# A change to a kernel

A Trainium2 kernel in Tile for eight cores. Each change is traced through the code before it is run; then its result is given, and at the end why.

## The inputs

From the reference program:

~~~python
D_MODEL = 1024
BATCH = 1
SEQ = 512
DEPTH = 2
N_MIXERS = 2
N_HGRN_LAYERS = (DEPTH + 1) // 2
N_ATTN_LAYERS = DEPTH // 2
HGRN_EXPAND = 128
HGRN_HEADS = D_MODEL // HGRN_EXPAND
HGRN_HEAD_K = HGRN_EXPAND
HGRN_HEAD_V = D_MODEL // HGRN_HEADS
HGRN_CHUNK = 32
ATTN_HEAD_DIM = 64
ATTN_HEADS = D_MODEL // (2 * ATTN_HEAD_DIM)
ATTN_BLOCK = 128
ROPE_THETA = 10000.0
MOE_GROUPS = 4
MOE_EXPERTS_PER_GROUP = 8
MOE_EXPERTS = MOE_GROUPS * MOE_EXPERTS_PER_GROUP
MOE_TOP_K = 2
MOE_FF = D_MODEL // 2
MOE_BLOCK = 256
DEEPNORM_ALPHA = (2 * DEPTH) ** 0.25
DEEPNORM_BETA = (8 * DEPTH) ** -0.25
NORM_EPS = 1e-5
kernel_name = "hybrid_hgrn2_diffattn_hmoe_deepnorm"
_drawn_inputs = setup_float32
def setup_float32(seed: int = 0) -> dict:
    key = jax.random.key(0)
    ks = jax.random.split(key, 24)
    D, F, E = D_MODEL, MOE_FF, MOE_EXPERTS
    nrm = lambda k, shape, s: jax.random.normal(k, shape, jnp.float32) * s
    hgrn_w_in = nrm(ks[6], (N_HGRN_LAYERS, D, 4 * D), D ** -0.5)
    hgrn_w_in = hgrn_w_in.at[:, :, 2 * D:3 * D].multiply(DEEPNORM_BETA)
    attn_w_in = nrm(ks[10], (N_ATTN_LAYERS, D, 3 * D), D ** -0.5)
    attn_w_in = attn_w_in.at[:, :, 2 * D:].multiply(DEEPNORM_BETA)
    return {
        "x": nrm(ks[0], (BATCH, SEQ, D), 1.0),
        "c": nrm(ks[1], (BATCH, D), 1.0),
        "ada_w": nrm(ks[2], (DEPTH, D, 6 * D), 0.5 * D ** -0.5),
        "ada_b": nrm(ks[3], (DEPTH, 6 * D), 0.02),
        "ln_g": 1.0 + nrm(ks[4], (DEPTH, 2, D), 0.02),
        "ln_b": nrm(ks[5], (DEPTH, 2, D), 0.02),
        "hgrn_w_in": hgrn_w_in,
        "hgrn_w_out": nrm(ks[7], (N_HGRN_LAYERS, D, D), DEEPNORM_BETA * D ** -0.5),
        "hgrn_lb": nrm(ks[8], (N_HGRN_LAYERS, HGRN_HEADS * HGRN_HEAD_K), 0.5),
        "hgrn_norm_w": 1.0 + nrm(ks[9], (N_HGRN_LAYERS, HGRN_HEAD_V), 0.02),
        "attn_w_in": attn_w_in,
        "attn_w_out": nrm(ks[11], (N_ATTN_LAYERS, D, D), DEEPNORM_BETA * D ** -0.5),
        "attn_lambda": nrm(ks[12], (N_ATTN_LAYERS, 4, ATTN_HEAD_DIM), 0.1),
        "attn_subln_w": 1.0 + nrm(ks[13], (N_ATTN_LAYERS, 2 * ATTN_HEAD_DIM), 0.02),
        "router_g_w": nrm(ks[14], (DEPTH, D, MOE_GROUPS), D ** -0.5),
        "router_g_b": nrm(ks[15], (DEPTH, MOE_GROUPS), 0.01),
        "router_e_w": nrm(ks[16], (DEPTH, D, E), D ** -0.5),
        "router_e_b": nrm(ks[17], (DEPTH, E), 0.01),
        "moe_w1": nrm(ks[18], (DEPTH, E, D, F), D ** -0.5),
        "moe_w3": nrm(ks[19], (DEPTH, E, D, F), D ** -0.5),
        "moe_w2": nrm(ks[20], (DEPTH, E, F, D), DEEPNORM_BETA * F ** -0.5),
    }
def setup_float32(seed=0):
    import zlib
    import numpy as np
    out = dict(_drawn_inputs(seed))
    spreads = {}
    factors = {'ada_b': 4.767,
     'hgrn_norm_w': 146.846,
     'attn_lambda': 8.0,
     'attn_subln_w': 110.116,
     'router_g_b': 198.155,
     'router_e_b': 168.593}
    for name, (base, spread) in spreads.items():
        noise = np.random.default_rng([zlib.crc32(name.encode()), seed]).standard_normal(out[name].shape)
        drawn = base * np.exp(spread * noise) if base else spread * noise
        out[name] = __import__('jax').numpy.asarray(drawn.astype(out[name].dtype))
    for name, factor in factors.items():
        out[name] = (out[name] * factor).astype(out[name].dtype)
    return out
def setup_inputs():
    return {k: jnp.asarray(v).astype(jnp.bfloat16) for k, v in setup_float32(0).items()}
~~~

## The kernel

This version passes the check below. Parts that the changes do not touch are left out, as marked.

~~~python
import math
import numpy as np
import ml_dtypes
from concourse import mybir
import concourse.bass as bass
from concourse.dve_ops import TENSOR_MUL_SAT
from concourse.kernels.custom_comms.mesh import tile_mesh_allgather_device, tile_mesh_alltoall_device
AF = mybir.ActivationFunctionType
ALU = mybir.AluOpType
AX = mybir.AxisListType
# ... lines 11 to 16 stand in the diff
BIG = 3.0e38
LINIT = 0.8 - 0.6 * math.exp(-0.3)
LEVELS = (1, 2, 4, 8, 16, 32, 64)
LNEXP = "natural_log_exp_and_others"
def input_shard_spec():
    A = ("core_a", "core_b", "hbm")
    F4 = ("core_a", "core_b")
    return {"c": (None, A), "ada_w": (None, A, None),
            "moe_w1": (None, None, None, F4), "moe_w3": (None, None, None, F4),
            "moe_w2": (None, None, F4, None)}
def _consts():
    parts, off = [], {}
    pos = 0
    def add(name, a):
        nonlocal pos
        a = np.asarray(a, np.float32)
        off[name] = (pos, a.shape[1])
        pos += a.shape[1]
        parts.append(a)
    add("ident", np.eye(128))
    add("ones", np.ones((128, 128)))
# ... lines 38 to 44 left out
    add("tri", t[:, None] < t[None, :])
# ... lines 46 to 56 left out
    return np.concatenate(parts, 1).astype(ml_dtypes.bfloat16), off
# ... lines 58 to 61 left out
def _body(tc, ins, outs):
    nc = tc.nc
    V, S_, T, GP = nc.vector, nc.scalar, nc.tensor, nc.gpsimd
    cnp, coff = _consts()
    NC0 = 256
    cdram = nc.inline_tensor(cnp, name="consts")
    p_ = np.arange(128)[:, None]
    slot_np = (64 * (p_ // 16) + p_ % 16 + 16 * np.arange(4)[None, :] + 1).astype(np.float32)
    sdram = nc.inline_tensor(slot_np, name="slots")
    with tc.sbuf_pool(name="sb", bufs=1) as sb, tc.sbuf_pool(name="ex", bufs=4) as ex:
        pid = nc.partition_id()
        consts = sb.tile([128, cnp.shape[1]], BF, name="consts_sb")
        def C(name):
            o, n = coff[name]
            return consts[:, o:o + n]
        ident = C("ident")
# ... lines 78 to 84 stand in the diff
        vA = sb.tile([128, 66], F32, name="vA")
        vK = sb.tile([128, 2, 4, 8], F32, name="vK")
        wrb = [sb.tile([128, 8, 40], BF, name="wrb%d" % i) for i in range(2)]
        rb = [sb.tile([64, 40], BF, name="rb%d" % i) for i in range(2)]
        lp = sb.tile([128, 256], BF, name="lp")
        for i in range(2):
            GP.memset(wrb[i][:, :, 4:8], 0.0)
            GP.memset(rb[i][:, 4:8], -3.0e38)
        slotid = sb.tile([128, 4], F32, name="slotid")
        xoA = sb.tile([128, 8, 64], F32, name="xoA", tag="xoA", bufs=2)
        awin = sb.tile([128, 8, 3, 128], BF, name="awin")
        og = sb.tile([128, 512], BF, name="og", tag="og")
        PT = sb.tile([128, 4, 512], BF, name="PT", tag="PT")
        vKb = sb.tile([128, 2, 4, 8], BF, name="vKb")
# ... lines 99 to 107 left out
        def bc(v, n=64):
            return v.unsqueeze(2).to_broadcast([128, 8, n])
        ewt = {}
        eslice = bass.ds
# ... lines 112 to 116 left out
        stage = sb.tile([128, 512, 8], BF, name="stage")
# ... lines 118 to 127 left out
        def load_up(i, g):
            h4 = (pid & 1) * 4
            w1 = ex.tile([128, 4, 8, 128], BF, name="w1")
            w3 = ex.tile([128, 4, 8, 128], BF, name="w3")
            w2 = ex.tile([128, 4, 1024], BF, name="w2")
            ewt[i, g] = (w1, w3, w2)
            for a in range(0, 4, 2):
                e = bass.ds(h4 + (g * 8 + a), 2)
                pdma(w1[:, a:a + 2, :, :].rearrange("p e k f -> p e (k f)"), ins["moe_w1"][i, e, :, :].rearrange("e (p k) f -> p e (k f)", p=128), w1[0:1, a, 0, 0:1])
                pdma(w3[:, a:a + 2, :, :].rearrange("p e k f -> p e (k f)"), ins["moe_w3"][i, e, :, :].rearrange("e (p k) f -> p e (k f)", p=128), w3[0:1, a, 0, 0:1])
        def load_down(i, g):
            h4 = (pid & 1) * 4
            w2 = ewt[i, g][2]
            for a in range(0, 4, 2):
                e = bass.ds(h4 + (g * 8 + a), 2)
                pdma(w2[:, a:a + 2, :], ins["moe_w2"][i, e, :, :].rearrange("e f d -> f e d"), w2[0:1, a, 0:1])
        def warm(ps, n, tag="warm"):
            wp = ps.tile([128, 256], F32, name="warm", tag=tag)
            for _ in range(n):
                T.matmul(wp[:], ident, consts[:, 0:256], start=True, stop=True)
        with tc.sbuf_pool(name="hpo", bufs=1) as ho:
# ... lines 149 to 152 left out
            with tc.sbuf_pool(name="ip", bufs=1) as ip:
# ... lines 154 to 175 left out
                def modpart(mps, lhs, out):
# ... lines 177 to 181 left out
                    S_.copy(hi[:, :n], p[:, :n, 0])
# ... lines 183 to 185 left out
                def alt(i, a, off):
                    v = aw[i, a][:, off:off + 1024].rearrange("r (p k) -> r k p", k=8)
# ... lines 188 to 190 left out
                tile_mesh_allgather_device(tc, mAall[:], mA[:], "R p f -> S p R f", replica_groups=G)
                GP.memset(stage[:], 0.0)
                for s in (1, 0, 2, 3):
                    if s == 1:
                        gate(mA[0:1, 0:1])
                    nc.sync.dma_start(out=win[:, :, s, :], in_=ins["hgrn_w_in"][0, :, bass.ds(pid * 128 + s * 1024, 128)].rearrange("(k p) f -> p k f", p=128))
# ... lines 197 to 218 left out
                for q in range(4):
                    for h in range(2):
                        p = ps.tile([128, 4, 128], BF, name="xtp", tag="xtp", bufs=2)
                        for a in range(4):
                            dt = h * 4 + a
                            T.transpose(p[:, a, :], x_sb[:, q, dt * 128:(dt + 1) * 128], ident)
                        if h:
                            V.tensor_copy(xT[:, 4:8, q * 128:(q + 1) * 128], p[:])
                        else:
                            S_.copy(xT[:, 0:4, q * 128:(q + 1) * 128], p[:])
                vB = sb.tile([128, 96], F32, name="vB")
                pv2 = ps.tile([128, 96], BF, name="pv2", tag="pv")
                T.transpose(pv2[:], vecB[:], ident[0:96, 0:96])
                V.tensor_copy(vB[:], pv2[:])
                V.tensor_reduce(mod[:, 0:16], mAall[:].rearrange("p r f -> p f r"), axis=AX.X, op=ALU.add)
                V.tensor_tensor(mod[:, 0:16], mod[:, 0:16], vB[:, 0:16], op=ALU.add)
                V.tensor_scalar(mod[:, 8:16], mod[:, 8:16], 1.0, None, op0=ALU.add)
                for dt in range(8):
                    if dt % 3 == 2:
                        S_.activation(hT[:, dt, :], xT[:, dt, :], AF.Identity, bias=mod[:, dt:dt + 1], scale=mod[:, 8 + dt:9 + dt])
# ... lines 239 to 250 left out
                S_.activation(KK[:], zp[:], AF.Sigmoid, scale=-1.0)
                V.tensor_scalar(xoA[:], xT[:, :, bass.ds(pid * 64, 64)], ALPHA, None, op0=ALU.mult)
                qp = proj(0)
                qb = ho.tile([128, 512], BF, name="qb", tag="qb")
                S_.copy(qb[:], qp[:])
# ... lines 256 to 262 left out
                S_.copy(vb[:], vp[:])
# ... lines 264 to 266 left out
                    sl = slice(q * 128, (q + 1) * 128)
                    T.matmul(pd[:, q, :], KK[:, sl], qb[:, sl], start=True, stop=True)
                ad = ho.tile([128, 4, 128], BF, name="ad", tag="ad")
                V.tensor_tensor(ad[:], pd[:], ident.unsqueeze(1).to_broadcast([128, 4, 128]), op=ALU.mult)
                pv = ps.tile([128, 66], BF, name="pv", tag="pv")
                T.transpose(pv[:], vecA[:], ident[0:66, 0:66])
                S_.copy(vA[:], pv[:])
                gp_ = proj(3)
                gs = ho.tile([128, 512], F32, name="gs", tag="gs")
                S_.activation(gs[:], gp_[:], AF.Sigmoid)
                S_.preload_act_table_set(LNEXP)
                gw = ho.tile([128, 512], F32, name="gw", tag="gw")
                V.scalar_tensor_tensor(gw[:], gp_[:], vA[:, 64:65], gs[:], op0=ALU.mult, op1=ALU.mult)
                mB0 = ho.tile([128, 48], F32, name="mB0")
# ... lines 281 to 287 stand in the diff
                    else:
                        V.tensor_reduce(mBs[:, 48:112], mB1all[:].rearrange("p r f -> p f r"), axis=AX.X, op=ALU.add)
                def finish_mod_p(i):
                    for dst, so, n in (((16, 0, 16), (32, 24, 16)), ((48, 48, 16), (64, 64, 16), (80, 88, 16)))[i]:
                        GP.tensor_tensor(mod[:, dst:dst + n], mBs[:, so:so + n], vB[:, dst:dst + n], op=ALU.add)
                    for o in ((32,), (56, 80))[i]:
                        GP.tensor_scalar(mod[:, o:o + 8], mod[:, o:o + 8], 1.0, None, op0=ALU.add)
                    GP.tensor_copy(vK[:, i], vKb[:, i])
                    for c, so in (((0, 16), (1, 40)), ((0, 80), (1, 104)))[i]:
                        GP.tensor_tensor(modK[:, i, c, :], mBs[:, so:so + 8], vK[:, i, c, :], op=ALU.add)
                    GP.tensor_scalar(modK[:, i, 1, :], modK[:, i, 1, :], 1.0, None, op0=ALU.add)
            Ks, Wp, cs, bb = [], [], [], []
            def combine(a, b, sc, sh, nm):
                A = sb.tile([128, 8], F32, name=nm + "A")
                B = sb.tile([128, 8], F32, name=nm + "B")
                GP.tensor_tensor(A[:], a, sc, op=ALU.mult)
                GP.tensor_tensor(B[:], b, sc, op=ALU.mult)
                GP.tensor_tensor(B[:], B[:], sh, op=ALU.add)
                return A, B
            def combineA(a, b, nm):
                A = sb.tile([128, 8], F32, name=nm + "A")
                B = sb.tile([128, 8], F32, name=nm + "B")
                GP.tensor_scalar(A[:], a, ALPHA, None, op0=ALU.mult)
                GP.tensor_scalar(B[:], b, ALPHA, None, op0=ALU.mult)
                return A, B
            wfs, prs, Bs = {}, {}, {}
            def router_prep_p(i):
                KA, KB = combine(vK[:, i, 2, :], vK[:, i, 3, :], modK[:, i, 1, :], modK[:, i, 0, :], "k%d" % i)
                A, B = combine(LNG(i, 0), LNB(i, 0), M(i, 4), M(i, 3), "s%d" % i)
                Ks.append((KA, KB))
                wf = sb.tile([128, 8, 40], F32, name="wf", tag="wf")
                GP.tensor_copy(wf[:], wrb[i][:])
                W = sb.tile([128, 8, 40], F32, name="Wp%d" % i)
                GP.tensor_tensor(W[:], wf[:], A[:].unsqueeze(2).to_broadcast([128, 8, 40]), op=ALU.mult)
                Wp.append(W)
                wfs[i], Bs[i] = wf, B
            def router_prep_t(ps, i):
# ... lines 325 to 327 left out
                for k in range(8):
                    T.matmul(pr_[:, 1, :], B[:, k:k + 1].to_broadcast([128, 64]), wf[:, k, :], start=(k == 0), stop=(k == 7))
# ... lines 330 to 339 left out
            if True:
# ... lines 341 to 346 left out
                load_up(0, 0)
                nc.sync.dma_start(out=lp[:], in_=ins["attn_lambda"][0:1, :, :].rearrange("o a b -> o (a b)").partition_broadcast(128))
                if True:
                    for q in range(4):
                        T.matmul(oT[:, q * 128:(q + 1) * 128], vb[:, q, :], ad[:, q, :], start=(q == 0), stop=False, skip_group_check=True)
                    for h in LEVELS:
                        if h == 4:
                            modpart(ps, std(0, 1) + alt(0, 1, 1024), mB0[:, 0:24])
                        if h == 8:
                            modpart(ps, std(0, 2) + alt(0, 2, 0), mB0[:, 24:48])
                            b0 = tc.collective(replica_groups=G, shared_outs=[mB0all[:]], sems=1)
                            c0 = b0.__enter__()
                            bcast_ag(c0, 0, mB0all[:], mB0[:], "R p f -> S p R f")
# ... lines 360 to 367 left out
                        V.tensor_tensor(al[:], pl[:], C("m%d" % h).unsqueeze(1).to_broadcast([128, 4, 64]), op=ALU.mult)
                        for q in range(4):
                            T.matmul(OV[:, q, :, 1, :], vb[:, q, :], al[:, q, :], start=False, stop=False, skip_group_check=True)
# ... lines 371 to 374 left out
                        V.tensor_tensor(Q2, Q2, FV[:, :, 0].unsqueeze(2).to_broadcast([128, nb, h]), op=ALU.mult)
                        GP.tensor_tensor(K2, K2, FV[:, :, 1].unsqueeze(2).to_broadcast([128, nb, h]), op=ALU.mult)
# ... lines 377 to 383 left out
                    S_.copy(a1[:], p1[:])
                    for a, (i, j) in enumerate(((1, 0), (3, 2))):
                        T.matmul(oT[:, i * 128:(i + 1) * 128], vb[:, j, :], a1[:, a, :], start=False, stop=False, skip_group_check=True)
# ... lines 387 to 392 left out
                    S_.copy(a2[:], p2[:])
                    for j in range(2):
                        T.matmul(oT[:, 256:512], vb[:, j, :], a2[:, j, :], start=False, stop=(j == 1), skip_group_check=True)
# ... lines 396 to 403 left out
                    for hh in range(2):
# ... lines 405 to 407 left out
                        T.matmul(ss[:], ones, sq[:, hs], start=True, stop=True)
                        sss.append(ss)
                    router_prep_t(ps, 0)
                    for hh in range(2):
                        hs = slice(hh * 256, hh * 256 + 256)
                        S_.activation(rs[:, hs], sss[hh][:], AF.Ln, bias=epsT[:], scale=1.0 / 128)
                        S_.activation(rs[:, hs], rs[:, hs], AF.Exp, scale=-0.5)
# ... lines 415 to 422 left out
                def outproj(i, og, wo, xoA, r, nwarm):
                    oall = sb.tile([128, 8, 64], BF, name="oall", tag="oall")
                    so = [oall[:]] + ([mB1all[:]] if i == 0 else [])
                    with tc.collective(replica_groups=G, shared_outs=so, sems=len(so)) as cc:
                        inc = cc.remote_dma_broadcast_einops(oall[:], og[:].rearrange("p (s f) -> p s f", s=8), remote_sem=cc.sems[0], rearrange="R p S f -> S p R f")
                        if i == 0:
                            bcast_ag(cc, 1, mB1all[:], mB1[:], "R p f -> S p R f")
                        cc.wait_inc(cc.sems[0], inc, acquire=[oall[:]])
                        if i == 0:
                            cc.wait_inc(cc.sems[1], 16, acquire=[mB1all[:]])
                    if i == 0:
                        gate(oall[0:1, 0, 0:1])
                        load_down(0, 0)
                    with tc.psum_pool(name="psC", bufs=1) as ps:
                        warm(ps, nwarm)
                        for dt in range(8):
# ... lines 439 to 441 left out
                            V.scalar_tensor_tensor(r[:, dt, :], yp[:, 0:64], M(i, 2)[:, dt:dt + 1], xoA[:, dt, :], op0=ALU.mult, op1=ALU.add)
                outproj(0, og, wout[0], xoA, r, 3)
                X1 = [combineA(LNG(i, 0), LNB(i, 0), "x1%d" % i) for i in range(2)]
                X2 = combineA(LNG(0, 1), LNB(0, 1), "x2")
        def ln_rows(ps, r, W=None):
# ... lines 447 to 454 left out
            for k in range(8):
                T.matmul(st[:, 36:37], rbf[:, k, :], ones[:, 0:1], start=(k == 0), stop=(k == 7))
            for k in range(8):
                T.matmul(st[:, 37:38], sqb[:, k, :], ones[:, 0:1], start=(k == 0), stop=(k == 7))
            for k in range(8):
                T.transpose(tr[:, k * 128:(k + 1) * 128], rbf[:, k, :], ident)
            if W is not None:
# ... lines 462 to 467 left out
            mu, m2, va, rs, nm = (sm[:, j:j + 1] for j in range(5))
            V.tensor_scalar(mu, st[:, 36:37], 1.0 / 1024, None, op0=ALU.mult)
            V.tensor_tensor(m2, mu, mu, op=ALU.mult)
            V.scalar_tensor_tensor(va, st[:, 37:38], 1.0 / 1024, m2, op0=ALU.mult, op1=ALU.subtract)
            V.tensor_scalar(va, va, 0.0, EPS, op0=ALU.max, op1=ALU.add)
            S_.activation(rs, va, AF.Ln)
            S_.activation(rs, rs, AF.Exp, scale=-0.5)
            V.scalar_tensor_tensor(nm, mu, -1.0, rs, op0=ALU.mult, op1=ALU.mult)
            return tr, st2, mu, rs, nm
        def send_rows(tr, mu, rs, nm, zall):
            zr = norm_rows(tr, mu, rs, nm)
            tile_mesh_allgather_device(tc, zall[:], zr[:], "R (q p) f -> S (R p) q f", sizes={"q": 4}, replica_groups=G)
        def norm_rows(tr, mu, rs, nm):
            zr = sb.tile([64, 1024], BF, name="zr", tag="zr")
            S_.activation(zr[:, 0:512], tr[:, 0:512], AF.Identity, bias=nm, scale=rs)
            V.tensor_scalar(zr[:, 512:1024], tr[:, 512:1024], mu, rs, op0=ALU.subtract, op1=ALU.mult)
            return zr
# ... lines 485 to 493 stand in the diff
                    zinc = bcast_ag(cc, 0, zall[:], zr[:], "R (q p) f -> S (R p) q f", sizes={"q": 4})
                    L = sb.tile([64, 40], F32, name="L", tag="L")
                    t_ = sb.tile([64, 40], F32, name="t_", tag="t_")
                    V.scalar_tensor_tensor(t_[:], cs[i][:], nm, bb[i][:], op0=ALU.mult, op1=ALU.add)
                    V.scalar_tensor_tensor(L[:], lg[:, 0:40], rs, t_[:], op0=ALU.mult, op1=ALU.add)
                    gx = sb.tile([64, 8], F32, name="gx", tag="gx")
                    gi = sb.tile([64, 8], mybir.dt.uint32, name="gi", tag="gi")
                    V.max(gx[:], L[:, 0:8])
                    V.max_index(gi[:], gx[:], L[:, 0:8])
                    gif = sb.tile([64, 1], F32, name="gif", tag="gif")
# ... lines 504 to 509 stand in the diff
                    gsum = sb.tile([64, 1], F32, name="gsum", tag="gsum")
                    S_.activation(ge[:], L[:, 0:4], AF.Exp, bias=gn[:], accum_out=gsum[:])
                    es = sb.tile([64, 4, 8], F32, name="es", tag="es")
                    V.tensor_tensor(es[:], L[:, 8:40].rearrange("p (g c) -> p g c", g=4), goh[:].unsqueeze(2).to_broadcast([64, 4, 8]), op=ALU.mult)
                    el = sb.tile([64, 8], F32, name="el", tag="el")
                    V.tensor_reduce(el[:], es[:].rearrange("p g c -> p c g"), axis=AX.X, op=ALU.add)
                    top = sb.tile([64, 8], F32, name="top", tag="top")
                    V.max(top[:], el[:])
                    tn = sb.tile([64, 1], F32, name="tn", tag="tn")
                    V.tensor_scalar(tn[:], top[:, 0:1], -1.0, None, op0=ALU.mult)
                    pe = sb.tile([64, 8], F32, name="pe", tag="pe")
                    S_.activation(pe[:], el[:], AF.Exp, bias=tn[:])
                    pw = sb.tile([64, 8], F32, name="pw", tag="pw")
                    den = sb.tile([64, 1], F32, name="den", tag="den")
                    V.scalar_tensor_tensor(pw[:], el[:], top[:, 1:2], pe[:], op0=ALU.is_ge, op1=ALU.mult)
# ... lines 525 to 533 stand in the diff
                    cc.wait_inc(cc.sems[0], zinc, acquire=[zall[:]])
                    cc.wait_inc(cc.sems[1], winc, acquire=[wall[:]])
                if i == 0:
                    gate(wall[0:1, 0, 0:1])
                    for g in range(1, 4):
                        load_up(0, g)
                        load_down(0, g)
                    for s in range(3):
                        pdma(awin[:, :, s, :], ins["attn_w_in"][0, :, bass.ds(pid * 128 + s * 1024, 128)].rearrange("(k p) f -> p k f", p=128), awin[0:1, 0, s, 0:1])
# ... lines 543 to 584 stand in the diff
                    e.move_shape([s1], [[(1, rg)]])
                    regs[nm, g] = s1
                    if strided:
# ... lines 588 to 646 stand in the diff
                        v8, a8 = regs["V8", g], regs["S8", g]
                        for dt in range(8):
                            p = ps.tile([128, 512], F32, name="ro", tag="ro", bufs=3)
                            for j in range(4):
                                T.matmul(p[:].shape_from_register(tr_), w2[:, j, dt * 128:(dt + 1) * 128], acts[g][:, j, :].shape_from_register(tr_), start=(j == 0), stop=(j == 3))
                            if dt % 2:
# ... lines 653 to 702 stand in the diff
                    rp_ = ps.tile([128, 512], F32, name="rp_")
                    rv = rp_[:].rearrange("m (r q j) -> m r q j", r=8, q=4)
# ... lines 705 to 711 stand in the diff
                    warm(ps, 12)
                    yv = yrecv[:].rearrange("p r (f k) -> p r k f", k=8)
                    for dt in range(8):
                        yp = ps.tile([128, 512], F32, name="yp2", tag="yp2", bufs=4)
                        for rr in range(8):
                            T.matmul(yp[:, 0:64], ident, yv[:, rr, dt, :], start=(rr == 0), stop=(rr == 7))
                        V.scalar_tensor_tensor(rout[:, dt, :], yp[:, 0:64], M(i, 5)[:, dt:dt + 1], xo[:, dt, :], op0=ALU.mult, op1=ALU.add)
            return rout
        def mid():
            finish_mod_p(1)
            router_prep_p(1)
            H2.append(combine(LNG(0, 1), LNB(0, 1), M(1, 1), M(1, 0), "h2"))
        H2 = []
        r = moe(0, r, mid, 14)
        with tc.sbuf_pool(name="ap", bufs=1) as ap:
            wout1 = ap.tile([128, 8, 1024], BF, name="wout1")
            zall2 = ap.tile([128, 4, 1024], BF, name="zall2")
            with tc.psum_pool(name="psM", bufs=1) as ps:
                tr, _, mu, rs, nm = ln_rows(ps, r)
                send_rows(tr, mu, rs, nm, zall2)
# ... lines 732 to 734 left out
            for g in (2, 3):
                load_up(1, g)
                load_down(1, g)
# ... lines 738 to 741 left out
            V.tensor_reduce(lsum[:], lpm[:], axis=AX.X, op=ALU.add)
# ... lines 743 to 750 left out
            xo2 = sb.tile([128, 8, 64], F32, name="xo2", tag="xoA", bufs=2)
            og = sb.tile([128, 512], BF, name="og2", tag="og")
            with tc.psum_pool(name="psF", bufs=1) as ps:
# ... lines 754 to 757 left out
                for k in range(8):
# ... lines 759 to 763 left out
                    else:
                        S_.activation(hall[:, k, :], p[:], AF.Identity, bias=HB[:, k:k + 1], scale=HA[:, k:k + 1])
                pj, tbs = [], []
                for s in range(2):
# ... lines 768 to 771 left out
                    S_.copy(tb[:], p[:])
# ... lines 773 to 777 left out
                    for tb in tbs:
                        p2 = ps.tile([128, 512], F32, name="arot", tag="hg", bufs=3)
                        T.matmul(p2[:], C("rot"), tb[:], start=True, stop=True)
# ... lines 781 to 787 left out
                for s in range(2):
                    ro = ap.tile([128, 512], BF, name="ro%d" % s)
                    V.tensor_tensor(ro[:], tbs[s][:], C("cos"), op=ALU.mult)
                    rb_ = ap.tile([128, 512], BF, name="rb_", tag="rb_", bufs=2)
                    V.tensor_tensor(rb_[:], p2s[s][:], C("sin"), op=ALU.mult)
                    V.tensor_tensor(ro[:], ro[:], rb_[:], op=ALU.add)
                    rp.append(ro)
                S_.copy(vtb[:], p[:])
                vtp = ps.tile([128, 4, 128], BF, name="vtp", tag="vtp")
                for q in range(4):
                    T.transpose(vtp[:, q, :], vtb[:, q * 128:(q + 1) * 128], ident)
                vb = ap.tile([128, 4, 128], BF, name="avb", tag="vb")
                S_.copy(vb[:], vtp[:])
                qr, kr = rp
            with tc.psum_pool(name="psH", bufs=1) as ps:
# ... lines 803 to 806 left out
                def score(q):
                    n = (q + 1) * 128
                    out = []
                    for m in range(2):
                        sp = ps.tile([128, 512], F32, name="sp", tag="sp", bufs=6)
                        ms = slice(m * 64, m * 64 + 64)
                        T.matmul(sp[:, :n], qr[ms, q * 128:q * 128 + 128], kr[ms, :n], start=True, stop=False, skip_group_check=True)
                        T.matmul(sp[:, n - 128:n], ident, C("neg"), start=False, stop=True, skip_group_check=True)
                        mx = ap.tile([128, 1], F32, name="mx", tag="mx", bufs=8)
                        V.reduce_max(mx[:], sp[:, :n], axis=AX.X)
# ... lines 817 to 819 left out
                        S_.activation(pb[:, :n], sp[:, :n], AF.Exp, bias=mx[:], scale=0.125, accum_out=sm[:])
                        out.append((pb, sm))
                    return out
                def mix(q, parts):
# ... lines 824 to 831 left out
                    for j in range(q + 1):
                        T.transpose(tp[:, j * 128:(j + 1) * 128], ab[:, j * 128:(j + 1) * 128], ident)
                    at = ap.tile([128, 512], BF, name="at", tag="at", bufs=2)
                    S_.copy(at[:, :n], tp[:, :n])
# ... lines 836 to 845 left out
                def norm(q0, q1):
# ... lines 847 to 849 left out
                    T.matmul(ss[:, :n], ones, sq[:, qs], start=True, stop=True)
                    S_.activation(rs[:, qs], ss[:, :n], AF.Ln, bias=epsT[:], scale=1.0 / 128)
                    S_.activation(rs[:, qs], rs[:, qs], AF.Exp, scale=-0.5)
# ... lines 853 to 864 left out
                V.tensor_copy(Pm2[:], PT[:, :, bass.ds(pid * 64, 64)])
# ... lines 866 to 868 left out
                xs = ps.tile([128, 8, 64], F32, name="xs2", tag="xs2")
                for k in range(8):
                    for q in range(4):
                        T.matmul(xs[:, k, :], zall2[:, q, k * 128:(k + 1) * 128], Pm2[:, q, :], start=(q == 0), stop=(q == 3))
                V.tensor_tensor(xo2[:], xs[:], bc(X2[0][:]), op=ALU.mult)
                V.tensor_tensor(xo2[:], xo2[:], bc(X2[1][:]), op=ALU.add)
# ... lines 875 to 877 left out
        with tc.sbuf_pool(name="fp", bufs=1) as fp, tc.psum_pool(name="psG", bufs=1) as ps:
# ... lines 879 to 882 left out
            tr, _, mu, rs, nm = ln_rows(ps, r)
# ... lines 884 to 890 left out
            tile_mesh_allgather_device(tc, fall[:], zr[:], "R (q p) f -> S (R p) q f", sizes={"q": 4}, replica_groups=G)
            warm(ps, 62)
            for t in range(4):
                fo = fp.tile([128, 1024], BF, name="fo", tag="fo", bufs=4)
                for h in range(2):
# ... lines 896 to 900 left out
                    else:
                        S_.copy(fo[:, 0:512], p[:])
                nc.sync.dma_start(out=outs[0][0, t * 128:(t + 1) * 128, :], in_=fo[:])
~~~

## The check

Each version is built for the chip and then run in the instruction-level simulator with its race detector on. The run must end, and the outputs must be finite and agree with the reference within bounds. A version can fail by a data race, a semaphore race, a deadlock, NaN or inf, wrong values, a read of memory that it has not written, or a refusal by the build. The simulator fills memory that was never written with NaN and refuses most reads of bytes that still belong to an earlier tile. Tile gives a tile its slot at its first write; tiles of one tag take their slots in the order in which the code first writes them, while other ready work may be reordered; a deadlock over slots is found when the kernel is built.

## Change 1, to the kernel above

~~~diff
--- before.py
+++ after.py
@@ -11,6 +11,7 @@
 BF = mybir.dt.bfloat16
 F32 = mybir.dt.float32
 I32 = mybir.dt.int32
+F16 = mybir.dt.float16
 G = [list(range(8))]
 ALPHA = 4 ** 0.25
 EPS = 1e-5
@@ -78,7 +79,7 @@
         ones = C("ones")
         onesf = sb.tile([128, 128], F32, name="onesf")
         GP.memset(onesf[:], 1.0)
-        iota1 = sb.tile([128, 512], F32, name="iota1")
+        iota1 = sb.tile([128, 512], F16, name="iota1")
         GP.iota(iota1[:], [[1, 512]], base=1, channel_multiplier=0, allow_small_or_imprecise_dtypes=True)
         mod = sb.tile([128, 96], F32, name="mod")
         modK = sb.tile([128, 2, 2, 8], F32, name="modK")
@@ -281,7 +282,7 @@
                 mB0all = ho.tile([128, 8, 48], F32, name="mB0all")
                 mBs = sb.tile([128, 112], F32, name="mBs")
                 mB1 = sb.tile([128, 64], F32, name="mB1")
-                mB1all = sb.tile([128, 8, 64], F32, name="mB1all")
+                mB1all = sb.tile([128, 8, 64], F32, name="mB1all", tag="xoA", bufs=2)
                 def finish_mod_v(i):
                     if i == 0:
                         V.tensor_reduce(mBs[:, 0:48], mB0all[:].rearrange("p r f -> p f r"), axis=AX.X, op=ALU.add)
@@ -485,9 +486,9 @@
         def moe(i, r, mid, nwarm):
             rout = sb.tile([128, 8, 64], F32, name="rout", tag="r2")
             with tc.sbuf_pool(name="mp", bufs=1) as mp:
-                zall = mp.tile([128, 4, 1024], BF, name="zall")
-                wt = sb.tile([64, 36], BF, name="wt", tag="wt")
-                wall = mp.tile([128, 4, 36], BF, name="wall")
+                zall = mp.tile([128, 4, 1024], BF, name="zall", tag="xw", bufs=2)
+                wt = sb.tile([64, 16], BF, name="wt", tag="wt")
+                wall = mp.tile([128, 4, 16], BF, name="wall")
                 with tc.collective(replica_groups=G, shared_outs=[zall[:], wall[:]], sems=2) as cc, tc.psum_pool(name="psL", bufs=1) as ps:
                     tr, lg, mu, rs, nm = ln_rows(ps, r, Wp[i])
                     zr = norm_rows(tr, mu, rs, nm)
@@ -504,6 +505,8 @@
                     V.tensor_scalar(gif[:], gi[:, 0:1], 1.0, None, op0=ALU.add)
                     goh = sb.tile([64, 4], F32, name="goh", tag="goh")
                     V.tensor_scalar(goh[:], iota1[0:64, 0:4], gif[:], None, op0=ALU.is_equal)
+                    V.tensor_scalar(wt[:, 12:16], iota1[0:64, 0:4], gif[:], None, op0=ALU.is_gt)
+                    V.tensor_copy(wt[:, 8:12], goh[:])
                     gn = sb.tile([64, 1], F32, name="gn", tag="gn")
                     S_.mul(gn[:], gx[:, 0:1], -1.0)
                     ge = sb.tile([64, 4], F32, name="ge", tag="ge")
@@ -525,9 +528,7 @@
                     V.reduce_sum(den[:], pw[:], axis=AX.X)
                     V.tensor_tensor(den[:], den[:], gsum[:], op=ALU.mult)
                     V.reciprocal(den[:], den[:])
-                    V.tensor_scalar(pw[:], pw[:], den[:], None, op0=ALU.mult)
-                    V.tensor_tensor(wt[:, 0:32].rearrange("p (g c) -> p g c", g=4), pw[:].unsqueeze(1).to_broadcast([64, 4, 8]), goh[:].unsqueeze(2).to_broadcast([64, 4, 8]), op=ALU.mult)
-                    V.tensor_copy(wt[:, 32:36], goh[:])
+                    V.tensor_scalar(wt[:, 0:8], pw[:], den[:], None, op0=ALU.mult)
                     winc = bcast_ag(cc, 1, wall[:], wt[:], "R (q p) f -> S (R p) q f", sizes={"q": 4})
                     if i == 0:
                         finish_mod_v(1)
@@ -543,42 +544,38 @@
                 with tc.psum_pool(name="psW", bufs=1) as ps:
                     warm(ps, nwarm)
                 S_.preload_act_table_set("silu_and_others")
-                xg = mp.tile([128, 8, 512], BF, name="xg", tag="xg")
+                xs = mp.tile([128, 8, 1024], BF, name="xs")
+                V.memset(xs[:, :, 512:1024], 0.0)
                 ycomp = mp.tile([128, 1024, 8], BF, name="ycomp")
-                key = mp.tile([128, 4, 4], F32, name="key")
+                gTs = mp.tile([128, 1024], BF, name="gTs")
+                V.memset(gTs[:, 512:1024], 0.0)
                 rank = mp.tile([128, 4], F32, name="rank")
+                P = mp.tile([128, 4, 512], BF, name="P", tag="act", bufs=2)
+                ci = mp.tile([1, 8], I32, name="ci")
                 h4 = (pid & 1) * 4
-                goh = wall[:, :, 32:36]
-                regs = {}
+                goh = wall[:, :, 8:12]
+                lt = wall[:, :, 12:16]
+                wm = mp.tile([128, 4, 32, 4], BF, name="wm")
+                GP.tensor_copy(wm[:], wall[:, :, bass.ds(h4, 4)].unsqueeze(2).to_broadcast([128, 4, 32, 4]))
+                regs, offr = {}, {}
                 with tc.psum_pool(name="psR", bufs=1) as ps:
-                    cum = ps.tile([128, 5, 4], F32, name="cum")
-                    for q in range(4):
-                        T.matmul(cum[:, 4, :], ones, goh[:, q, :], start=(q == 0), stop=(q == 3))
-                    for q in range(4):
-                        T.matmul(cum[:, q, :], C("tri"), goh[:, q, :], start=True, stop=(q == 0))
+                    cum = ps.tile([128, 6, 4], F32, name="cum")
+                    for q in range(4):
+                        T.matmul(cum[:, 0:4, :], ones, lt[:, q, :].unsqueeze(1).to_broadcast([128, 4, 4]), start=(q == 0), stop=False, skip_group_check=True)
+                    for q in range(4):
                         for q2 in range(q):
-                            T.matmul(cum[:, q, :], ones, goh[:, q2, :], start=False, stop=(q2 == q - 1))
-                    cnt = mp.tile([128, 4], F32, name="cnt")
-                    ci = mp.tile([1, 8], I32, name="ci")
+                            T.matmul(cum[:, q, :], ones, goh[:, q2, :], start=False, stop=False, skip_group_check=True)
+                        T.matmul(cum[:, q, :], C("tri"), goh[:, q, :], start=False, stop=True, skip_group_check=True)
+                    for a, v in ((4, goh), (5, lt)):
+                        for q in range(4):
+                            T.matmul(cum[:, a, :], ones, v[:, q, :], start=(q == 0), stop=(q == 3), skip_group_check=True)
+                    key = mp.tile([128, 4, 4], F32, name="key")
+                    V.scalar_tensor_tensor(key[:], cum[:, 0:4, :], 1.0, goh, op0=ALU.add, op1=ALU.mult)
+                    V.tensor_reduce(rank[:], key[:], axis=AX.X, op=ALU.add)
+                    for q in range(4):
+                        V.tensor_scalar(P[:, q, :], iota1[:], rank[:, q:q + 1], None, op0=ALU.is_equal)
                     V.tensor_scalar(ci[:, 0:4], cum[0:1, 4, :], 1.0, None, op0=ALU.max)
-                    V.tensor_copy(cnt[:], cum[:, 4, :])
-                    V.scalar_tensor_tensor(key[:], cum[:, 0:4, :], 1.0, goh, op0=ALU.add, op1=ALU.mult)
-                    off = mp.tile([128, 4], F32, name="off")
-                    def offsets():
-                        V.memset(off[:, 0:1], 0.0)
-                        for g in range(3):
-                            V.tensor_tensor(off[:, g + 1:g + 2], off[:, g:g + 1], cnt[:, g:g + 1], op=ALU.add)
-                        V.tensor_scalar(ci[:, 4:8], off[0:1, :], 8.0, None, op0=ALU.mult)
-                        tmp = mp.tile([128, 4, 4], F32, name="rktmp")
-                        V.tensor_tensor(tmp[:], goh, off[:].unsqueeze(1).to_broadcast([128, 4, 4]), op=ALU.mult)
-                        V.tensor_tensor(tmp[:], tmp[:], key[:], op=ALU.add)
-                        V.tensor_reduce(rank[:], tmp[:], axis=AX.X, op=ALU.add)
-                wms = {}
-                def make_wm(g):
-                    w = mp.tile([128, 4, 32, 4], BF, name="wm", tag="wm", bufs=2)
-                    GP.tensor_copy(w[:], wall[:, :, bass.ds(h4 + 8 * g, 4)].unsqueeze(2).to_broadcast([128, 4, 32, 4]))
-                    wms[g] = w
-                make_wm(0)
+                    V.tensor_copy(ci[:, 4:8], cum[0:1, 5, :])
                 def load_regs(nm, e, g, strided):
                     rg = e.value_load(ci[0:1, g:g + 1], min_val=1, max_val=512)
                     s1 = e.shape_register(g)
@@ -588,59 +585,64 @@
                         s8 = e.shape_register(4 + g)
                         e.move_shape([s8], [[(8, rg)]])
                         regs[nm + "8", g] = s8
-                offr = {}
-                PG = {}
-                def make_P(g):
-                    P = mp.tile([128, 4, 512], BF, name="P", tag="P", bufs=2)
-                    vr = regs["V", g]
-                    for q in range(4):
-                        V.tensor_scalar(P[:, q, :].shape_from_register(vr), iota1[:].shape_from_register(vr), key[:, q, g:g + 1], None, op0=ALU.is_equal)
-                    PG[g] = P
-                def load_off(g):
-                    offr[g] = (V if g == 3 else GP).value_load(ci[0:1, 4 + g:5 + g], min_val=0, max_val=4096)
+                def load_off(nm, e, g):
+                    offr[nm, g] = e.value_load(ci[0:1, 4 + g:5 + g], min_val=0, max_val=512)
+                xws, gws = {0: xs[:, :, 0:512]}, {0: gTs[:, 0:512]}
+                acts = {}
+                def window(g):
+                    load_off("V", V, g)
+                    xw = mp.tile([128, 8, 512], BF, name="xw", tag="xw", bufs=2)
+                    gw_ = mp.tile([128, 512], BF, name="gw_", tag="gw_", bufs=1)
+                    V.tensor_copy(xw[:], xs[:, :, bass.ds(offr["V", g], 512)])
+                    V.tensor_copy(gw_[:], gTs[:, bass.ds(offr["V", g], 512)])
+                    xws[g], gws[g] = xw[:], gw_[:]
                 with tc.psum_pool(name="psD", bufs=1) as ps:
-                    def gather(g):
-                        tr_, vr, ar = regs["T", g], regs["V", g], regs["S", g]
-                        for k in range(8):
-                            p = ps.tile([128, 512], F32, name="ro", tag="ro", bufs=3)
-                            lh = zall[:].rearrange("t q (p k) -> t q k p", k=8)
-                            for q in range(4):
-                                T.matmul(p[:].shape_from_register(tr_), lh[:, q, k, :], PG[g][:, q, :].shape_from_register(tr_), start=(q == 0), stop=(q == 3))
-                            KA, KB = Ks[i]
-                            if k % 2:
-                                V.tensor_scalar(xg[:, k, :].shape_from_register(vr), p[:].shape_from_register(vr), KA[:, k:k + 1], KB[:, k:k + 1], op0=ALU.mult, op1=ALU.add)
-                            else:
-                                S_.activation(xg[:, k, :].shape_from_register(ar), p[:].shape_from_register(ar), AF.Identity, bias=KB[:, k:k + 1], scale=KA[:, k:k + 1])
-                    acts = {}
+                    lh = zall[:].rearrange("t q (p k) -> t q k p", k=8)
+                    KA, KB = Ks[i]
+                    for k in range(8):
+                        p = ps.tile([128, 512], F32, name="ro", tag="ro", bufs=3)
+                        for q in range(4):
+                            T.matmul(p[:], lh[:, q, k, :], P[:, q, :], start=(q == 0), stop=(q == 3))
+                        if k % 2:
+                            V.tensor_scalar(xs[:, k, 0:512], p[:], KA[:, k:k + 1], KB[:, k:k + 1], op0=ALU.mult, op1=ALU.add)
+                        else:
+                            S_.activation(xs[:, k, 0:512], p[:], AF.Identity, bias=KB[:, k:k + 1], scale=KA[:, k:k + 1])
+                        if k == 2:
+                            load_regs("V", V, 0, True)
+                            load_regs("S", S_, 0, True)
+                        if k == 4:
+                            load_regs("S", S_, 1, True)
+                            for g in range(4):
+                                load_regs("T", T, g, False)
+                    gp_ = ps.tile([128, 512], F32, name="gp_", tag="gb", bufs=1)
+                    for q in range(4):
+                        T.matmul(gp_[:], wm[:, q].rearrange("p a b -> p (a b)"), P[:, q, :], start=(q == 0), stop=(q == 3))
+                    S_.copy(gTs[:, 0:512], gp_[:])
                     def up(g):
                         w1, w3, _ = ewt[i, g]
                         tr_, vr, ar = regs["T", g], regs["V", g], regs["S", g]
-                        act = mp.tile([128, 4, 512], BF, name="act", tag="act", bufs=1)
+                        act = mp.tile([128, 4, 512], BF, name="act", tag="act", bufs=2)
                         acts[g] = act
-                        if g < 3:
-                            make_wm(g + 1)
-                        gp_ = ps.tile([128, 512], F32, name="gp_", tag="gb", bufs=1)
-                        for q in range(4):
-                            T.matmul(gp_[:].shape_from_register(tr_), wms[g][:, q].rearrange("p a b -> p (a b)"), PG[g][:, q, :].shape_from_register(tr_), start=(q == 0), stop=(q == 3))
-                        gT = mp.tile([128, 512], BF, name="gT", tag="gT", bufs=1)
-                        V.tensor_copy(gT[:].shape_from_register(vr), gp_[:].shape_from_register(vr))
+                        xw, gw_ = xws[g], gws[g]
                         for j in range(4):
                             if j == 0 and g < 3:
                                 load_regs("V", V, g + 1, True)
-                            if j == 2 and g < 3:
-                                make_P(g + 1)
                             h1 = ps.tile([128, 512], F32, name="h1", tag="h1", bufs=2)
                             h3 = ps.tile([128, 512], F32, name="h3", tag="h3", bufs=2)
                             gb = ps.tile([128, 512], F32, name="gb", tag="gb", bufs=1)
                             for h, w in ((h1, w1), (h3, w3)):
                                 for k in range(8):
-                                    T.matmul(h[:].shape_from_register(tr_), w[:, j, k, :], xg[:, k, :].shape_from_register(tr_), start=(k == 0), stop=(k == 7))
-                            T.matmul(gb[:].shape_from_register(tr_), ident[:, j:j + 1].to_broadcast([128, 128]), gT[:].shape_from_register(tr_), start=True, stop=True)
+                                    T.matmul(h[:].shape_from_register(tr_), w[:, j, k, :], xw[:, k, :].shape_from_register(tr_), start=(k == 0), stop=(k == 7))
+                            T.matmul(gb[:].shape_from_register(tr_), ident[:, j:j + 1].to_broadcast([128, 128]), gw_.shape_from_register(tr_), start=True, stop=True)
                             s = mp.tile([128, 512], BF, name="s", tag="s", bufs=2)
                             S_.activation(s[:].shape_from_register(ar), h1[:].shape_from_register(ar), AF.Silu)
-                            t = mp.tile([128, 512], BF, name="t", tag="t", bufs=2)
+                            t = mp.tile([128, 512], BF, name="t", tag="t", bufs=1)
                             V.custom_op(TENSOR_MUL_SAT, out=t[:].shape_from_register(vr), in0=h3[:].shape_from_register(vr), in1=s[:].shape_from_register(vr), s0=BIG, s1=-BIG)
                             V.custom_op(TENSOR_MUL_SAT, out=act[:, j, :].shape_from_register(vr), in0=gb[:].shape_from_register(vr), in1=t[:].shape_from_register(vr), s0=BIG, s1=-BIG)
+                            if j == 1 and g < 3:
+                                window(g + 1)
+                        if g < 2:
+                            load_regs("S", S_, g + 2, True)
                     def down(g):
                         w2 = ewt[i, g][2]
                         tr_, vr, ar = regs["T", g], regs["V", g], regs["S", g]
@@ -653,50 +655,40 @@
                                 V.tensor_copy(stage[:, :, dt].shape_from_register(v8), p[:].shape_from_register(vr))
                             else:
                                 S_.activation(stage[:, :, dt].shape_from_register(a8), p[:].shape_from_register(ar), AF.Identity)
-                        yf = ycomp[:].rearrange("p s k -> p (s k)")
-                        sf = stage[:].rearrange("p s k -> p (s k)")
-                        (V if g == 3 else GP).tensor_copy(yf[:, bass.ds(offr[g], 4096)] if g else yf[:, 0:4096], sf)
-                    load_regs("V", V, 0, True)
-                    load_regs("T", T, 0, False)
-                    load_regs("S", S_, 0, True)
-                    make_P(0)
-                    load_regs("T", T, 1, False)
-                    gather(0)
-                    load_regs("S", S_, 1, True)
-                    offsets()
-                    for g in range(4):
-                        up(g)
-                        if g == 0 and mid is not None:
-                            mid()
-                        if g:
-                            load_off(g)
-                        if g < 3:
-                            gather(g + 1)
-                            if g < 2:
-                                load_regs("S", S_, g + 2, True)
-                                load_regs("T", T, g + 2, False)
+                        if g in (1, 2) and not (g == 2):
+                            load_off("G", GP, g)
+                        if g < 2:
+                            GP.tensor_copy(ycomp[:, bass.ds(offr["G", g], 512), :] if g else ycomp[:, 0:512, :], stage[:])
                         else:
-                            S_.preload_act_table_set(LNEXP)
-                            Pm = mp.tile([128, 4, 64], BF, name="Pm")
-                            im = mp.tile([128, 64], F32, name="im")
-                            V.tensor_copy(im[:], iota1[:, bass.ds(pid * 64, 64)])
-                            for q in range(4):
-                                V.tensor_scalar(Pm[:, q, :], im[:], rank[:, q:q + 1], None, op0=ALU.is_equal)
-                        down(g)
-                        if i == 0 and g < 2:
-                            load_up(1, g)
-                            load_down(1, g)
-                yrecv = mp.tile([128, 8, 512], BF, name="yrecv", tag="xg")
+                            V.tensor_copy(ycomp[:, bass.ds(offr["V", g], 512), :], stage[:])
+                    xo = sb.tile([128, 8, 64], F32, name="xo", tag="xoA", bufs=2)
+                    XA, XB = X1[i]
+                    xsp = ps.tile([128, 8, 64], F32, name="xsp", tag="ro", bufs=3)
+                    for k in range(8):
+                        for q in range(4):
+                            T.matmul(xsp[:, k, :], zall[:, q, k * 128:(k + 1) * 128], P[:, q, bass.ds(pid * 64, 64)], start=(q == 0), stop=(q == 3))
+                    V.tensor_tensor(xo[:], xsp[:], bc(XA[:]), op=ALU.mult)
+                    V.tensor_tensor(xo[:], xo[:], bc(XB[:]), op=ALU.add)
+                    up(0)
+                    if mid is not None:
+                        mid()
+                    up(1)
+                    down(0)
+                    if i == 0:
+                        load_up(1, 0)
+                        load_down(1, 0)
+                    up(2)
+                    down(1)
+                    if i == 0:
+                        load_up(1, 1)
+                        load_down(1, 1)
+                    up(3)
+                    S_.preload_act_table_set(LNEXP)
+                    down(2)
+                    down(3)
+                yrecv = mp.tile([128, 8, 512], BF, name="yrecv", tag="xw", bufs=2)
                 tile_mesh_alltoall_device(tc, yrecv[:], ycomp[:].rearrange("p s k -> p (s k)")[:, 0:4096].rearrange("p (s f) -> p s f", s=8), replica_groups=G)
                 with tc.psum_pool(name="psE", bufs=1) as ps:
-                    xs = ps.tile([128, 8, 64], F32, name="xs")
-                    xo = sb.tile([128, 8, 64], F32, name="xo", tag="xoA", bufs=2)
-                    XA, XB = X1[i]
-                    for k in range(8):
-                        for q in range(4):
-                            T.matmul(xs[:, k, :], zall[:, q, k * 128:(k + 1) * 128], Pm[:, q, :], start=(q == 0), stop=(q == 3))
-                    V.tensor_tensor(xo[:], xs[:], bc(XA[:]), op=ALU.mult)
-                    V.tensor_tensor(xo[:], xo[:], bc(XB[:]), op=ALU.add)
                     rh = mp.tile([128, 2, 4], BF, name="rh")
                     V.tensor_copy(rh[:, 0, :], rank[:])
                     V.tensor_tensor(rh[:, 1, :], rank[:], rh[:, 0, :], op=ALU.subtract)
@@ -705,7 +697,7 @@
                     for q in range(4):
                         for a in range(2):
                             T.matmul(rv[:, :, q, :], rh[:, a, q:q + 1].to_broadcast([128, 128]), ident, start=(a == 0), stop=(a == 1))
-                    rr_ = mp.tile([128, 512], F32, name="rr_", tag="P", bufs=2)
+                    rr_ = mp.tile([128, 512], F32, name="rr_", tag="act", bufs=2)
                     S_.copy(rr_[:], rp_[:])
                     for q in range(4):
                         V.tensor_scalar(PT[:, q, :], rr_[:], slotid[:, q:q + 1], None, op0=ALU.is_equal)
~~~

### Trace

1. The hunks in order.
 - `F16` is named.
 - `iota1` becomes fp16.
 - `mB1all` joins tag `xoA`, bufs 2.
 - `zall` joins tag `xw`, bufs 2. `wt` and `wall` shrink from 36 to 16 columns.
 - `wt` columns 12:16 get a greater-than mask and 8:12 the one-hot. `wt[:, 0:8]` gets the weights.
 - Sorted slots replace per-group gathers: `xs`, `gTs`, a 6x4 `cum`, one `P` in tag `act`, one `wm`, and `window(g)`.
 - `up` reads `xws`/`gws`; `down` writes `ycomp` at token offsets; `xo` moves before `up(0)`.
 - `yrecv` moves to `xw`; `rr_` moves to `act`.

2. fp16 `iota1`. The values 1 to 512 are exact in fp16, below 2048. Its readers compare with fp32 `[P, 1]` scalars; the Trainium skill's VectorE scalar-operand page says a pointer scalar is read at its own dtype and converted. Equality stays exact.

3. Tag `xoA`, in order of first write: `xoA` slot 0, `mB1all` slot 1, `xo`(0), `xo2`, `xo`(1).
 - `xo`(0) needs `xoA` free; its last reader is in `outproj(0)`, earlier.
 - `xo2` needs `mB1all` free; its reader is `finish_mod_v(1)`, called in `moe(0)`.
 - `xo`(1) needs `xo`(0) free; it is read at the end of `moe(0)`.
 - Remote cores write `mB1all` into slot 1, which has no earlier tenant. All three waits point backwards.

4. Are all 16 columns of `wt` written before `bcast_ag`? 12:16 by the `is_gt`, 8:12 by `V.tensor_copy(wt[:, 8:12], goh[:])`, 0:8 by the final `tensor_scalar`. `gif` precedes the first. Nothing is unwritten.

5. Offsets by hand. For a token of group 2, `gif` is 3, and `iota1[0:4]` is 1,2,3,4, so `lt` is 0,0,0,1. Summed over tokens, `lt[g]` counts tokens whose group is below g, which is group g's start. `cum[:, q, g]` is that start plus earlier blocks' counts plus the strict prefix from `tri`. Adding 1, masking by `goh` and reducing gives ranks 1 to 512, each once. `P` therefore fills every column 0:512.

6. PSUM bits in `cum`, one bank. The first `lt` matmul over 0:4 has start at q=0, clearing the bank and setting 16 columns. The remaining `lt`, `ones` and `tri` matmuls use start=False and add. Row 4's start then clears the bits of rows 0:4, but the PSUM page says bits are cleared and not data, and those sums are finished. Row 5's start does the same to finished row 4. Can the order flip on PE? These matmuls share the same ready inputs and are traced in order; the skill says MATMULs complete in program order. The broadcast operand `[128, 4, 4]` matches 16 output columns. The result is exact in fp32.

7. Weights. `wm[t, q, a, b]` is weight `h4 + b` of the token's own group. `gp_` row m holds expert m % 4, so `ident[:, j:j + 1]` broadcast picks row j. `load_up` takes experts `h4 + g*8 + a`, which agrees. Each slot belongs to one group, so no group mask is needed.

8. Windows. `xs` 0:512 comes from the gather and 512:1024 from `V.memset`; `gTs` likewise. The offset is at most 512, so a 512-wide read ends at 1024 or less, all written. `gws[0]` and `xws[0]` are access patterns, and `gw_` and `xw` are used as such. An odd bf16 offset is legal under element alignment.

9. `gw_` has bufs=1, and `window(2)` stands at j=1 of `up(1)`, while `gws[1]` is still read by the `gb` matmuls of j=2 and j=3. Does this cycle?
 - The second `gw_` copy needs the release of the first, after the j=3 `gb` matmul.
 - That matmul needs `gb` free (bufs=1), hence the j=2 `custom_op` on VectorE, written after the copy in the code.
 - The j=2 and j=3 VectorE instructions read `h3`, `s`, `gb`, `t` and need nothing from `window(2)`. They are other ready work, and no later tile of tag `gw_` is among them, so they can be scheduled ahead.
 - The next shape-register load on VectorE is in `up(2)`, after the copy can go.
 No cycle remains, only lost overlap. `window(3)` in `up(2)` has the same shape.

10. Tag `xw`: `zall` s0, xw1 s1, xw2 s0, xw3 s1, `yrecv` s0. xw2 needs `zall` released; its last readers are the gather and `xsp`, both before `up(0)`. xw3 needs `up(1)` done, and it is written in `up(2)`. `yrecv` needs `up(2)` done. Every tile is 8192 bytes per partition, so addresses agree.

11. Tag `act`: `P`, act0, act1, act2, act3, `rr_`. act1 needs `P` free: gather, `gp_` and `xsp` precede. act2 needs `down(0)`, which precedes `up(2)`. act3 needs `down(1)`, before `up(3)`. `rr_` needs `down(2)`. This order is why `down` lags by no more than one.

12. PSUM in `psD`: ro 3, gb 1, h1 2, h3 2, eight banks. `xsp` is 2048 bytes in `ro`; each k-group finishes before the next start clears bits.

13. Registers. V0 and S0 load at k=2, S1 and all T at k=4. V1 to V3 load at j=0 of the preceding `up`; S2 and S3 at the ends of `up(0)` and `up(1)`. `offr["V", 2]` and `["V", 3]` are loaded in `window`; `["G", 1]` in `down(1)`. All precede use.

14. `ycomp` overlaps: group g writes 512 slots from its start, with a stale or zero tail, then g+1 overwrites from its own start. The order is GP, GP, V, V, with write-after-write tracked by Tile on overlapping ranges. An empty group processes one foreign column, later overwritten by the owner; if the offset is 512 it lands past the sent 4096 elements. `stage` begins zeroed, so the tails are finite.

15. `P[:, q, bass.ds(pid * 64, 64)]` is a register-offset moving operand on TensorE, new for that engine. It selects the same columns as the old `Pm`, and stays within 512. `pid` already serves several engines; the Trainium skill does not say anything against it.

16. Space in `mp`, per partition. Before, about 53.6 KB. Now: xw 16384, xs 16384, ycomp 16384, act 8192, gTs 2048, s 2048, wm, gw_ and t 1024 each, small ones about 300: about 64.8 KB. `sb` gives back 1024 for `iota1` and 2048 for `mB1all`, so the net growth is near 8 KB. `ex` is 98304. The visible `sb` tiles are around 40 to 45 KB including an estimate for `consts`. That lands under about 208 KiB by a few KiB, but the total cannot be formed, because `consts` and several `sb` tiles are left out.

17. Weighing. Sorting arithmetic, accumulation bits, tag orders and register loads close on printed lines. The riskiest new access is the single-buffered `gw_` rewritten inside the `up` that still reads it; it closes because `custom_op` on `gb` and `t` does not depend on it. Space and the TensorE offset remain as doubts for the build. The forecast is a pass.

Verdict before the run: it passes the check (chance of passing: 80 in 100).

### Result

The version deadlocked.

~~~text
concourse.bass_interp.DeadlockException: Deadlock detected!
Tile gw__1543 (needed by I-1545, InstTensorCopy from kernel.py::597) is waiting for a slot of tag 'gw_' (without tag= or offset=, a tile's tag is its name) of pool 'mp' (bufs=1); all of that tag's slots are held by gw__1367.
Tile gb_1573 (needed by I-1590, InstMatmult from kernel.py::636) is waiting for a slot of tag 'gb' (without tag= or offset=, a tile's tag is its name) of pool 'psD' (bufs=1); all of that tag's slots are held by gb_1548.
Tile w2_1664 (needed by I-1674, InstDMACopy from kernel.py::123) is waiting for a slot of tag 'w2' (without tag= or offset=, a tile's tag is its name) of pool 'ex' (bufs=4); all of that tag's slots are held by w2_1012, w2_428, w2_982, w2_997.
If the tiles on a line above must be live at the same time, raise bufs= for their tag or give some of them another tag.
Core 0, ins I-1569, InstCustomDveAnt from kernel.py::640 deadlocked waiting for instruction I-1545, InstTensorCopy from kernel.py::597 to start in instruction I-1569
Core 0, ins I-1570, InstCustomDveAnt from kernel.py::641 deadlocked waiting for instruction I-1569, InstCustomDveAnt from kernel.py::640 to complete in instruction I-1570
Core 0, ins I-1594, InstCustomDveAnt from kernel.py::640 deadlocked waiting for instruction I-1570, InstCustomDveAnt from kernel.py::641 to start in instruction I-1594
Core 0, ins I-1594, InstCustomDveAnt from kernel.py::640 deadlocked waiting for instruction I-1569, InstCustomDveAnt from kernel.py::640 to start in instruction I-1594
Core 0, ins I-1595, InstCustomDveAnt from kernel.py::641 deadlocked waiting for instruction I-1590, InstMatmult from kernel.py::636 to complete in instruction I-1595
Core 0, ins I-1595, InstCustomDveAnt from kernel.py::641 deadlocked waiting for instruction I-1594, InstCustomDveAnt from kernel.py::640 to complete in instruction I-1595
[cut]
~~~

## Trying a fix

Step 9 names this cycle but wrongly lets VectorE work overtake it. The change's `if j == 1 and g < 3:` puts `window(2)` inside `up(1)`. Its gw_ copy, I-1545 at line 597, needs the only slot, held by gw__1367 until the j=3 `gb` matmul, I-1590 at line 636. I-1590 wants gb_1573 while gb_1548 of j=2 holds tag `gb`. The reader of gb_1548 is I-1570 (line 641), which waits for I-1569 (line 640), and I-1569 waits for I-1545 to start: a closed ring. The w2_1664 line follows from it, because `down(0)` comes after `up(1)`. The repair chosen is to place the rewrite after the last read of the old window. Moving the call to j=3 does so without space; a second `gw_` buffer would add 1024 bytes. The same call also serves `window(3)`.

~~~diff
--- before.py
+++ after.py
@@ -640,5 +640,5 @@
                             V.custom_op(TENSOR_MUL_SAT, out=t[:].shape_from_register(vr), in0=h3[:].shape_from_register(vr), in1=s[:].shape_from_register(vr), s0=BIG, s1=-BIG)
                             V.custom_op(TENSOR_MUL_SAT, out=act[:, j, :].shape_from_register(vr), in0=gb[:].shape_from_register(vr), in1=t[:].shape_from_register(vr), s0=BIG, s1=-BIG)
-                            if j == 1 and g < 3:
+                            if j == 3 and g < 3:
                                 window(g + 1)
                         if g < 2:
~~~

At j=3 every `gb` matmul and both `custom_op` lines of `up(g)` already precede the copy, so the release of `gw_` depends only on earlier work. The needed `xw` slot is freed by `up(g - 1)` or by `xsp`, also earlier, and `up(g + 1)` still finds its window. No byte is added. What remains is a fault that the deadlock hid: the register-offset read of `P` on TensorE, or the overlapping `ycomp` writes. Chance of passing: 85 in 100.

The patched version passed the check.

The run confirms that placing `window(g + 1)` at j=3 clears the deadlock; the patched version was not run on a chip. It cures the fault for the check. The faults feared in the forecast did not show. Given up is the earlier place of the `xw` copy, which did not need to move, and of all of `window(1)`. The `gw_` copies of `window(2)` and `window(3)` could not have run before the j=3 `gb` matmul in any case. No other place needs mending.

## Why change 1 failed

The deciding rule comes from the message: a copy waiting for its slot holds the VectorE `custom_op`s traced after it. The message prints that order edge; what made it is not printed. `window(1)` was exempt, since `gws[0]` is `gTs`. Before the change, `gT` was rewritten at the head of `up`, after every `gb` matmul that read the old one.

On a chip. The build stops while the instructions are being ordered, so no program exists and nothing reaches a chip.

The trace in hindsight. Step 9 found the exact cycle and then dismissed it: "They are other ready work ... so they can be scheduled ahead." That VectorE work traced after a copy stuck for a slot may pass it was assumed from the general allowance for reordering, with no printed line to support it. The step treated reordering as a guarantee. Its statement that the j=2 and j=3 instructions "need nothing from `window(2)`" holds for data only.

Step 17 repeated the error by naming this place as the riskiest and closing it with the same argument.

Step 16's "about 53.6 KB" and "about 64.8 KB" agree with the sum of the printed `mp` tiles; only the total over all pools rested on an estimate. The patched version adds no tile and passed, so the space suffices. The same run bears out step 15 for the check: the register offset on TensorE was accepted. Step 10 rightly cleared `xw`.

To carry over. When a single-buffered tile is refilled in the middle of a loop whose later trips still read the old tile, follow the chain in code order on the refilling engine; if those trips need that engine's later instructions to free another slot, do not count on reordering to break the cycle.
